# A change to a kernel

A Trainium2 kernel in raw Bass. Each change is traced through the code before it is run; then its result is given, and at the end why.

## The inputs

From the reference program:

~~~python
D_MODEL = 1024
BATCH = 1
SEQ = 256
DEPTH = 2
DEC_BATCH = 8
DEC_SEQ = 1
PAST_LEN = 2048
PAGE_SIZE = 128
N_META = 16
D_A = D_MODEL // 2
S5_GROUP = 16
S5_GROUPS = D_A // S5_GROUP
S5_STATE = 64
DT_MIN = 1e-3
DT_MAX = 1e-1
D_B = D_MODEL // 2
RW_HEAD = 64
RW_HEADS = D_B // RW_HEAD
LORA_W = 64
LORA_A = 64
LORA_G = 128
GN_EPS = 64e-5
P_RW = 3 * D_B + LORA_W + LORA_A + LORA_G
P_IN = D_A + P_RW + 2 * D_MODEL
D_FF = 2816
N_EXPERTS = 8
TOP_K = 2
D_EXPERT = 3584
N_DENSE = (DEPTH + 1) // 2
N_MOE = DEPTH // 2
RMS_EPS = 1e-6
kernel_name = 'hybrid_gated_s5_rwkv7_moe_step'
~~~

The reference program's inputs, by name, type and shape:

~~~text
x_prompt: float32 [1, 256, 1024]
x_sample: float32 [8, 1, 1024]
state_s5_re: float32 [2, 8, 32, 64]
state_s5_im: float32 [2, 8, 32, 64]
state_rwkv: float32 [2, 8, 8, 64, 64]
state_shift: float32 [2, 8, 1792]
meta_tokens: float32 [16, 1024]
norm_mix: float32 [2, 1024]
w_in: float32 [2, 1024, 4352]
s5_lam_re: float32 [2, 32, 64]
s5_lam_im: float32 [2, 32, 64]
s5_log_dt: float32 [2, 32]
s5_b_re: float32 [2, 32, 64, 16]
s5_b_im: float32 [2, 32, 64, 16]
s5_c_re: float32 [2, 32, 16, 64]
s5_c_im: float32 [2, 32, 16, 64]
s5_d: float32 [2, 512]
s5_glu1: float32 [2, 512, 1024]
s5_glu2: float32 [2, 512, 1024]
rw_mu: float32 [2, 1792]
rw_w0: float32 [2, 512]
rw_w_up: float32 [2, 64, 512]
rw_a0: float32 [2, 512]
rw_a_up: float32 [2, 64, 512]
rw_g_up: float32 [2, 128, 512]
rw_k_k: float32 [2, 512]
rw_k_a: float32 [2, 512]
rw_r_k: float32 [2, 8, 64]
rw_gn_g: float32 [2, 512]
rw_gn_b: float32 [2, 512]
rw_w_bo: float32 [2, 512, 1024]
w_out: float32 [2, 1024, 1024]
norm_ffn: float32 [2, 1024]
ffn_w1: float32 [1, 1024, 2816]
ffn_w3: float32 [1, 1024, 2816]
ffn_w2: float32 [1, 2816, 1024]
moe_router: float32 [1, 1024, 8]
moe_w1: float32 [1, 8, 1024, 3584]
moe_w3: float32 [1, 8, 1024, 3584]
moe_w2: float32 [1, 8, 3584, 1024]
norm_final: float32 [1024]
~~~

## The kernel

This version passes the check below. Parts that the changes do not touch are left out, as marked.

~~~python
import math
from contextlib import ExitStack
import numpy as np
import concourse.bass as bass
from concourse import mybir
ALU = mybir.AluOpType
ACT = mybir.ActivationFunctionType
AX = mybir.AxisListType
F32 = mybir.dt.float32
I32 = mybir.dt.int32
U32 = mybir.dt.uint32
F32R = mybir.dt.float32r
P = 128
DEPTH = 2
D = 1024
DC = D // P
N_META = 16
TP = 272
NS = 8
T = TP + NS
# ... lines 21 to 25 left out
NK = TP // L4
LEVELS = 8
XW = 1 + NK + NS
# ... lines 29 to 33 left out
PIN = DA + PRW + 2 * D
CIN = PIN // P
DFF = 2816
# ... lines 37 to 48 stand in the diff
FIRST_CHUNK = TP % CH
CHUNKS = [slice(FIRST_CHUNK + CH * c, FIRST_CHUNK + CH * (c + 1)) for c in range(TP // CH)]
NCH = len(CHUNKS)
# ... lines 52 to 67 left out
SLOT = 2048
RING = 7
WIN_TILES = [2] * 15 + [1] * 4
S_WIN, S_GLU, S_WBO, S_WOUT = len(WIN_TILES), 4, 2, 4
# ... lines 72 to 79 stand in the diff
PV = {}
_at = 0
for _n, _w in (("norm_mix", DC), ("norm_ffn", DC), ("d", CA), ("mu", CR), ("w0", CB), ("a0", CB),
# ... lines 83 to 87 left out
TWO_PI = 2 * math.pi
C1 = 6.28125
C2 = float(np.float32(TWO_PI - C1))
# ... lines 91 to 110 stand in the diff
        def sb(name, shape, dt=F32):
            return ctx.enter_context(nc.sbuf_tensor(name, shape, dt))
        def sem(name):
            return ctx.enter_context(nc.semaphore(name))
        arena = sb("arena", [P, 29472])
        arena_at = nc.sbuf_base - 4 * 29472
        def half(name, at, *shape):
            return nc.alloc_sbuf_tensor_at(name, [P, *shape], F32R, offset=arena_at + 4 * at).ap()
        ring = sb("ring", [P, RING, SLOT])
        ring_at = nc.sbuf_base - 4 * RING * SLOT
# ... lines 121 to 123 left out
        ident = sb("ident", [P, P])
        before = sb("before", [P, P])
# ... lines 126 to 147 left out
        token_i, row_i = sb("token_i", [P, 1], I32), sb("row_i", [P, NJ], I32)
        ids = sb("ids", [P, 10])
        pools = [ctx.enter_context(nc.psum_tensor(f"bank{i}", [P, 512], F32)) for i in range(8)]
        def ar(at, *shape):
            n = 1
            for s in shape:
                n *= s
            v = arena[:, at:at + n]
            if len(shape) == 1:
                return v
            names = "abcd"[:len(shape)]
            return v.rearrange(f"p ({' '.join(names)}) -> p {' '.join(names)}",
                               **{k: s for k, s in zip(names[1:], shape[1:])})
# ... lines 161 to 196 left out
        fw_hi = [half(f"fw_hi{i}", at, SLOT) for i, at in enumerate((23232, 25280, 27328, 0))]
        route = ar(14560, 12, 3, E)
        w_lo = [nc.alloc_sbuf_tensor_at(f"w_lo{i}", [P, SLOT], F32R, offset=ring_at + 4 * SLOT * i).ap() for i in range(RING)]
        he = ar(12288, DC, CAP)
# ... lines 201 to 213 stand in the diff
                 "y5_done", "lora_ps", "lora_in", "lora_out", "exps", "z_ready", "kk_sq", "kk_ps", "kk_norm", "cum_ready",
                 "bonus_in", "bonus_ps", "bonus_out", "fm_ready", "glu_ps", "glu_value_ps", "glu_sig", "glu_out",
                 "tok_ps", "tok_out", "s_tok_ps", "s_tok_out",
# ... lines 217 to 223 left out
                 "count_out", "sel_ready", "rows_stored", "list_out", "row_scaled", "row_out", "got", "y_cleared", "y_row_out", "y_last_out", "y_row_stored", "y_loaded", "y_sum", "gt_ps", "he_out",
                 "st_ps", "st_out", "sel_ps", "sel_out", "eup_silu", "eup_act", "et_ps", "et_out", "em_ps",
# ... lines 226 to 234 stand in the diff
            return slot(MIX_AT[l] + S_WIN - HELD + 1 + i)
        def unit(u_, engine):
            return S[f"unit{u_}_{engine}"]
        def room(l, unit, i, n=1):
            k = ROOM * unit + i
            if unit < 2:
                at = held(l, k // 8)[:, k % 8 * 256:(k % 8 + n) * 256]
            else:
                k -= 2 * ROOM
                at = ar(4480 + 256 * k if k < 8 else 7840 + 256 * (k - 8), 256 * n)
            return at.rearrange("p (f t) -> p f t", f=CB * n)
        def tokens(l, m, j):
            k = 2 * ROOM + 2 * j
            if m:
                at = ar(13056 + 512 * j, 512)
            else:
                at = held(l, k // 8)[:, k % 8 * 256:(k % 8 + 2) * 256]
# ... lines 252 to 275 left out
        def _(sp):
            sp.dma_start(lam[:], a["lam"]).then_inc(S["lam_in"], 16)
            sp.dma_start(ones[:], a["ones"]).then_inc(S["ones_in"], 16)
            for i in range(2):
                q = slice(4 * i, 4 * i + 4)
                sp.dma_start(x[:, q], a["x"][:, q]).then_inc(S[f"x_in{i}"], 16)
            for t, n in FIRST:
                sp.dma_start(t[:], a[n]).then_inc(S["first_in"], 16)
            for s in range(RING):
                sp.dma_start(ring[:, s, :], a["wstream"][s]).then_inc(slot_in[s], 16)
# ... lines 286 to 305 stand in the diff
                sp.dma_start(a["y"][:, q], h[:, q, N_META:T]).then_inc(S["y_stored"], 16)
            sp.wait_ge(S["y_stored"], 64)
        @block.gpsimd
        def _(pool):
            def gather(i):
                pool.wait_ge(S["rows_stored"], 48)
                pool.wait_ge(S["list_out"], i + 1)
                pool.indirect_dma_start(h_got[0:CAP], None, a["tokens"], bass.IndirectOffsetOnAxis(token_i[0:CAP, 0:1].bitcast(U32), 0))\
                    .then_inc(S["got"], 16)
            def scatter(i):
                pool.wait_ge(S["y_cleared"], 16 * (i // E + 1))
                pool.wait_ge(S["y_row_out"], i + 1)
# ... lines 318 to 322 left out
            def one_pass(p):
# ... lines 324 to 330 left out
                pool.wait_ge(S["y_row_stored"], 16 * NJ * (i0 + E))
                for m, (t0, nt) in enumerate(M_TILES):
                    q = slice(CAP + 2 * (t0 - N_META), CAP + 2 * (t0 - N_META + nt))
                    pool.dma_start(y_got[0:nt, m], a["parts"][q].rearrange("(t j) d -> t j d", j=2)).then_inc(S["y_loaded"], 16)
            def next_pass(p):
                pool.wait_ge(S["y_loaded"], p * 48)
                pool.dma_start(a["parts"][CAP:Y_ROWS], a["zeros"]).then_inc(S["y_cleared"], 16)
                one_pass(p)
            for l in range(DEPTH):
# ... lines 340 to 346 left out
                if l == 0:
                    pool.dma_start(a["parts"][CAP:Y_ROWS], a["zeros"]).then_inc(S["y_cleared"], 16)
# ... lines 349 to 375 left out
        def _(pe):
            def mm(out, lhsT, rhs, start=True, stop=True, **k):
                return nc.tensor.matmul(out, lhsT, rhs, start=start, stop=stop, **k)
            def products(out, pairs, done, release=False):
                for i, (w, r) in enumerate(pairs):
                    ins = mm(out, w, r, i == 0, i == len(pairs) - 1)
                    if i == 0 and release:
                        ins.then_inc(S["weights_used"], 1)
                if done is not None:
                    ins.then_inc(S[done], 1)
            def give_back():
                pe.nop().then_inc(S["weights_used"], 1)
            def arrived(n):
                pe.wait_ge(slot_in[n % RING], 16 * (n // RING + 1))
            def norm(i):
                for c in range(DC):
                    pe.wait_ge(S["norm_sq"], DC * i + c + 1)
                    last = mm(pools[0][:, 0:wide(i >= 3)], ones[:], squares(i)[:, c, own(i >= 3)], c == 0, c == DC - 1)
                    if c == 0 and i in (1, 3):
                        last.then_inc(S["weights_used"], 1)
                last.then_inc(S["norm_ps"], 1)
            def proj_tile(l, n, at):
# ... lines 398 to 403 left out
                if n == 0:
                    for k in range(DC):
                        pe.wait_ge(S["h_ready"], 2 * l * DC + k + 1)
                        last = mm(pools[0][:, 0:T], w[:, j, k, :], h[:, k, :], k == 0, k == DC - 1)
                        if k == 0 and l:
                            last.then_inc(S["weights_used"], 1)
# ... lines 410 to 434 left out
            def inputs(l, half_):
# ... lines 436 to 440 left out
                for i in range(2):
                    aa = 2 * half_ + i
                    for c in range(2):
                        at = (2 * i + c) * (NK + NS)
# ... lines 445 to 453 left out
            def y5_tile(l, aa):
# ... lines 455 to 466 left out
                for i in range(L4):
                    lo, n = (i * NK, NK) if i < 3 else (3 * NK, NK + NS)
                    for c in range(2):
                        for b in range(4):
                            j = 4 * aa + b
                            src = xs[:, j, c, 0:NK] if i < 3 else xs[:, j, c, 1:XW]
# ... lines 473 to 475 left out
            def glu_half(l, n, c):
                s = MIX_AT[l] + S_WIN + n // 2
                bank = glu_bank(n, c)
# ... lines 479 to 543 left out
            def s_tokens(l, j):
                bank = 5
# ... lines 546 to 549 left out
                src = (z[:, 8:12, :], beta_e, chi_e)[j]
# ... lines 551 to 578 left out
            def s_state(l):
# ... lines 580 to 586 left out
                for f in range(CB):
                    for par in range(2):
                        last = mm(pools[7][half_(par), f * N:(f + 1) * N], s_tok[1][t, f, par, :], s_u[t, f, par, :],
                                  False, True, skip_group_check=True)
# ... lines 591 to 616 left out
            def token_rows(l, m, j):
                bank = ((5, 5, 5), (1, 3, 5))[m][j]
# ... lines 619 to 626 left out
                src = (z[:, 8:12, :], beta_e, chi_e)[j]
# ... lines 628 to 755 left out
            def samples_rows(l, i):
# ... lines 757 to 761 left out
                for j, row in enumerate((0, 32)):
                    for f in range(CB):
                        src = (sm[:, f, :, 0], z[:, 8 + f, TP:T], beta_e[:, f, TP:T], chi_e[:, f, TP:T])[2 * i + j]
# ... lines 765 to 873 left out
            def finish_rwkv(l):
                pe.wait_ge(S["o_out"], 2 * (l + 1))
                pe.wait_ge(S["so_out"], CB * (l + 1))
                pe.nop().then_inc(S["weights_used"], S_GLU + HELD - 1)
# ... lines 878 to 916 left out
            def mix(l):
                norm(2 * l)
                at, n = [], 0
# ... lines 920 to 946 left out
            def split_products(out, w, r, start, stop, release=False):
                (wh, wl), (rh, rl) = w, r
                first = mm(out, wh, rh, start, False)
                if release:
                    first.then_inc(S["weights_used"], 1)
# ... lines 952 to 986 left out
            def routing():
# ... lines 988 to 1003 left out
                for m, (t0, nt) in enumerate(M_TILES):
                    o = pools[2][0:nt, m * E:(m + 1) * E]
                    for mp in range(m):
                        mm(o, ones[:, 0:nt], chosen[:, mp, 1:E + 1], mp == 0, False)
                    mm(o, before[0:nt, 0:nt], chosen[0:nt, m, 1:E + 1], m == 0, True)
                for m, (t0, nt) in enumerate(M_TILES):
                    last = mm(pools[2][:, 3 * E:4 * E], ones[0:nt, :], chosen[0:nt, m, 1:E + 1], m == 0, m == 2)
                last.then_inc(S["count_ps"], 1)
            def turn_gathered(k):
                for half_ in range(2):
# ... lines 1014 to 1020 stand in the diff
                if n == 0:
                    pe.wait_ge(S["y_sum"], k * 3 + 3)
# ... lines 1023 to 1029 stand in the diff
                return slice(GT * k, GT * k + GT)
            def combine_last(k):
                pe.wait_ge(S["sel_out"], k * NJ + NJ)
                pe.wait_ge(S["y_last_out"], k + 1)
                pe.wait_ge(S["em_out"], k * 2 * DC + DC)
                for half_ in range(2):
                    for j in range(NJ):
                        for c in range(4):
                            last = mm(pools[LAST_BANKS[half_][c]][:, 0:TM], y_row[quarter(c), j, half_ * P:(half_ + 1) * P],
                                      sel_t[quarter(c), j, :], j == 0, j == NJ - 1)
# ... lines 1040 to 1046 stand in the diff
                    last.then_inc(S["sel_ps"], 1)
            def list_slots(i):
                pe.wait_ge(S["sel_ready"], i + 1)
# ... lines 1050 to 1112 stand in the diff
                with pe.Fori(0, E - 1) as e:
                    expert(e + i0)
                expert(i0 + (E - 1), p)
                combine_last(p)
            def experts():
# ... lines 1118 to 1121 left out
                with pe.If(npass > 1):
                    with pe.Fori(1, npass) as p:
# ... lines 1124 to 1135 left out
        def _(ac):
            def fn(out, in_, func, **k):
                return nc.scalar.activation(out, in_, func, **k)
            def ffn_rounded(n):
                k = FFN_AT + n
                ac.wait_ge(slot_in[k % RING], 16 * (k // RING + 1))
                fn(fw_hi[n % 4], slot(k), ACT.Identity).then_inc(S["ffn_hi"], 1)
            def norm(i):
# ... lines 1144 to 1158 left out
                fn(rstd[:, 0, own(i >= 3)], pools[0][:, 0:wide(i >= 3)], ACT.Sqrt, scale=1.0 / D, bias=eps[:, 0:1]).then_inc(S["norm_rt"], 1)
            def proj_out(l, n):
                ac.wait_ge(S["proj_ps"], CIN * l + n + 1)
                src = pools[n % 3][:, 0:T]
# ... lines 1163 to 1174 left out
            def inputs(l, half_):
                ac.wait_ge(S["f_ps"], 2 * l + half_ + 1)
                for b in range(4):
                    src = pools[4 + b][:, 0:4 * (NK + NS)].rearrange("p (a c k) -> p a c k", a=2, c=2)
                    fn(xs[:, 8 * half_ + b:8 * half_ + b + 5:4, :, 1:XW], src, ACT.Identity).then_inc(S["f_out"], 1)
            def mix(l):
# ... lines 1181 to 1202 left out
                for i in range(3):
                    for f in range(CB):
                        k = 4 * i + f
                        ac.wait_ge(S["lora_ps"], 3 * CB * l + k + 1)
                        src = pools[4 + k % 4][:, 0:T]
# ... lines 1208 to 1225 left out
                fn(kr[:, :, 1, :], cum, ACT.Exp, scale=-math.exp(-0.5)).then_inc(S["exps"], 1)
                ac.wait_ge(S["exps"], 3 * l + 1)
                fn(beta_e, chi_e, ACT.Exp, scale=-math.exp(-0.5)).then_inc(S["exps"], 1)
                fn(kr[:, :, 0, :], cum_x, ACT.Exp, scale=-math.exp(-0.5)).then_inc(S["exps"], 1)
# ... lines 1230 to 1239 left out
                fn(rstd[:, 0, own(l)], pools[4][:, 0:wide(l)], ACT.Sqrt, scale=1.0 / N, bias=eps[:, 1:2]).then_inc(S["o_std"], 1)
            def copied(done, of, n, out, in_):
                ac.wait_ge(of, n)
                fn(out, in_, ACT.Identity).then_inc(done, 1)
# ... lines 1244 to 1286 left out
            def outputs(l, m):
                ac.wait_ge(S["o_ps"], 2 * l + m + 1)
                for c in range(2):
                    fn(o_t[:, :, CHUNKS[2 * m + c]], quad(4 * m + 1 + 2 * c, 1), ACT.Identity).then_inc(S["o_act"], 1)
# ... lines 1291 to 1356 left out
            def ffn():
                norm(1)
                for g in range(DC // 2):
                    ac.wait_ge(S["h_ready"], DC + 2 * g + 2)
                    fn(h_hi[:, 2 * g:2 * g + 2], h_f[:, 2 * g:2 * g + 2], ACT.Identity).then_inc(S["h_hi_out"], 1)
                for n in range(AHEAD, S_FUP + S_FDOWN + AHEAD):
                    m = n - AHEAD
                    if m < CF:
                        ac.wait_ge(S["up_ps"], m + 1)
                        fn(silu_s[:, m % 2, :], pools[2 * (m % 2)][:, 0:T], ACT.Silu).then_inc(S["up_silu"], 1)
                    if n < S_FUP + S_FDOWN:
                        if n >= 4:
                            ac.wait_ge(S["weights_used"], FFN_AT + n - 3)
                        ffn_rounded(n)
                    if m < CF:
                        ac.wait_ge(S["act_ready"], m + 1)
                        fn(act_hi[:, m, :], act_f[:, m % 2, :], ACT.Identity).then_inc(S["act_hi_out"], 1)
            def routing():
                norm(3)
                for m, (t0, nt) in enumerate(M_TILES):
                    for half_ in range(2):
                        n = 2 * m + half_
                        ac.wait_ge(S["ht_ps"], n + 1)
                        fn(h_tok[0:nt, m, 512 * half_:512 * half_ + 512], pools[4 + n % 4][0:nt, :], ACT.Identity)\
                            .then_inc(S["ht_out"], 1)
                    ac.wait_ge(S["ht_out"], 2 * m + 2)
                    ac.dma_start(a["tokens"][t0 - N_META:t0 - N_META + nt], h_tok[0:nt, m]).then_inc(S["rows_stored"], 16)
                ac.wait_ge(S["gates_in"], 1)
                fn(route[:, 6, :, 0:2], route[:, 5, :, 0:2], ACT.Sigmoid).then_inc(S["gates_out"], 1)
            def used(i, n):
                ac.wait_ge(S["weights_used"], i * S_EXPERT + (S_DENSE + n))
# ... lines 1388 to 1427 stand in the diff
                    expert(e + i0)
                expert(i0 + (E - 1), p)
# ... lines 1430 to 1436 stand in the diff
                ac.wait_ge(S["n_ready"], 1)
                npass = ac.value_load(n_int[0:1, 0:1], min_val=1, max_val=3)
                with ac.If(npass > 1):
                    with ac.Fori(1, npass) as p:
# ... lines 1441 to 1454 left out
        def _(dve):
# ... lines 1456 to 1563 left out
            def scan(l):
# ... lines 1565 to 1578 left out
                for k, src, dst, n in levels:
# ... lines 1580 to 1582 left out
                    t0, t1 = (t[:, :, :, 0:n] for t in scan_t)
# ... lines 1584 to 1591 left out
                v.nop().then_inc(S["scan_done"], 1)
# ... lines 1593 to 1599 left out
            def mix(l):
# ... lines 1601 to 1696 left out
                v.nop().then_inc(S["x_ready"], 1)
# ... lines 1698 to 1911 left out
            def ffn():
# ... lines 1913 to 1915 left out
                at = PV["norm_ffn"][0]
# ... lines 1917 to 1948 left out
                v.nop().then_inc(S["x_ready"], 1)
            def routing():
# ... lines 1951 to 1954 left out
                v.tensor_copy(row_i[:], ids[:, 6:6 + NJ]).then_inc(S["row_out"], 1)
# ... lines 1956 to 1979 left out
                for m in range(3):
                    stt(out=table[:, m, 1:E + 1, 2], in0=route[:, 8, m], scalar=ids[:, 3 + m:4 + m], in1=table[:, m, 1:E + 1, 2],
                        op0=ALU.mult, op1=ALU.add)
                    ins = ts(table[:, m, 1:E + 1, 1], table[:, m, 1:E + 1, 1], ids[:, m:m + 1], None, ALU.mult)
# ... lines 1984 to 1991 left out
                dve.wait_ge(S["count_ps"], 1)
                for m, (t0, nt) in enumerate(M_TILES):
# ... lines 1994 to 2000 stand in the diff
                step(ts(route[:, 11, 0, 2:3], route[:, 11, 0, 0:1], 2 * CAP + 0.5, None, ALU.is_gt))
                step(tt(route[:, 11, 0, 1:2], route[:, 11, 0, 1:2], route[:, 11, 0, 2:3], ALU.add))
                v.tensor_copy(n_int[:], route[:, 11, 0, 1:2]).then_inc(S["n_ready"], 1)
            def select(e):
                for m, (t0, nt) in enumerate(M_TILES):
                    v.tensor_scalar(sel[0:nt, m, :], iota[0:nt, 0:CAP], place[0:nt, m, bass.ds(e, 1)],
                                    chosen[0:nt, m, bass.ds(e, 1)], ALU.is_equal, ALU.mult)
# ... lines 2008 to 2018 stand in the diff
                dve.wait_ge(S["y_loaded"], p * 48 + 48)
                for m, (t0, nt) in enumerate(M_TILES):
                    v.tensor_tensor(y_got[0:nt, m, 0], y_got[0:nt, m, 0], y_got[0:nt, m, 1], ALU.add).then_inc(S["y_sum"], 1)
            def combined(k, n, chunk, bank):
                dve.wait_ge(S["em_ps"], k * 2 * DC + (n + 1))
# ... lines 2024 to 2054 stand in the diff
                tokens_out(i0)
                if first:
                    count_passes()
                    dve.wait_ge(S["n_ready"], 1)
                    passes.append(dve.value_load(n_int[0:1, 0:1], min_val=1, max_val=3))
                with dve.Fori(0, E - 1) as e:
# ... lines 2061 to 2065 left out
            def experts():
                one_pass(0, 0, True)
                npass = passes[0]
                with dve.If(npass > 1):
                    with dve.Fori(1, npass) as p:
                        v.tensor_scalar(place, place, float(CAP), None, ALU.subtract).then_inc(S["place_moved"], 1)
                        dve.wait_ge(S["place_moved"], p)
                        one_pass(p, p * E)
                v.memset(w_slot, 0.0).then_inc(S["x_ready"], 1)
# ... lines 2075 to 2106 left out
def _slot(parts):
    out = np.zeros((P, SLOT), np.float32)
    at = 0
# ... lines 2110 to 2116 left out
def _stream(i):
    slots = []
    for l in range(DEPTH):
        n = 0
        cols = [*range(CA, CA + CR), *range(CA), *range(CA + CR, CIN)]
        for k in WIN_TILES:
            slots.append(_slot([_tile(i["w_in"][l], c) for c in cols[n:n + k]]))
            n += k
        for n in range(0, DC, 2):
            slots.append(_slot([_tile(i[w][l], n + j) for j in range(2) for w in ("s5_glu1", "s5_glu2")]))
        for n in range(0, DC, 4):
            slots.append(_slot([_tile(i["rw_w_bo"][l], n + j) for j in range(4)]))
        for n in range(0, DC, 2):
            slots.append(_slot([_tile(i["w_out"][l], n + j) for j in range(2)]))
        if l == 0:
            for n in range(CF):
                slots.append(_slot([_tile(i[w][0], n) for w in ("ffn_w1", "ffn_w3")]))
            blocks = [_tile(i["ffn_w2"][0], n)[:, k] for n in range(DC) for k in range(CF)]
            for b in range(0, len(blocks), 16):
# ... lines 2136 to 2152 stand in the diff
    a["pv"] = np.concatenate([_cols(i[names[k]].reshape(DEPTH, -1)) for k in PV], 2)
    a["nfin"] = _cols(i["norm_final"])
    def states(v):
        return _cols(v.reshape(DEPTH, G5 * S5P)).reshape(P, DEPTH * JT)
    a["lam"] = np.stack([states(i["s5_lam_re"]), states(i["s5_lam_im"]),
                         states(np.repeat(i["s5_log_dt"][:, :, None], S5P, 2))], 1)
    a["x0"] = np.stack([_cols(i[k].reshape(DEPTH, NS, -1)).transpose(0, 1, 3, 2) for k in ("state_s5_re", "state_s5_im")], 2)
    a["s0"] = i["state_rwkv"].reshape(DEPTH, NS, CB, 2, N, N).transpose(0, 3, 5, 2, 1, 4).reshape(DEPTH, P, CB, NS, N)
    a["shift0"] = _cols(i["state_shift"]).transpose(0, 1, 3, 2)
    a["router"] = i["moe_router"][0].reshape(DC, P, E).transpose(1, 0, 2)
# ... lines 2163 to 2184 left out
def kernel(**inputs):
# ... lines 2186 to 2193 left out
    a["parts"] = nc.dram_tensor("parts_dram", (Y_ROWS, D), F32, kind="Internal").ap()
# ... lines 2195 to 2197 left out
~~~

## The check

Each version is built for the chip and then run in the instruction-level simulator with its race detector on. The run must end, and the outputs must be finite and agree with the reference within bounds. A version can fail by a data race, a semaphore race, a deadlock, NaN or inf, wrong values, a read of memory that it has not written, or a refusal by the build. The simulator fills memory that was never written with NaN and refuses most reads of bytes that still belong to an earlier tile.

## Change 1, to the kernel above

~~~diff
--- before.py
+++ after.py
@@ -37,12 +37,15 @@
 CF = DFF // P
 E = 8
 DE = 3584
-FW = 512
-NG = DE // FW
 CAP = 96
 GT = 32
 NJ = CAP // GT
-WC = FW // 4
+NQ = P // GT
+SG = 2
+WC = DE // SG // NQ
+NB = DE // NQ // P
+SB = (3, 4)
+DQ = D // NQ
 TM = T - N_META
 M_TILES = [(N_META, 128), (N_META + 128, 128), (TP, NS)]
 CH = 64
@@ -72,8 +75,11 @@
 S_MIX = S_WIN + S_GLU + S_WBO + S_WOUT
 S_FUP, S_FDOWN = CF, DC * CF // 16
 S_DENSE = 2 * S_MIX + S_FUP + S_FDOWN
-S_EXPERT = 6 * NG
-assert S_DENSE % RING == 0 and S_EXPERT % RING == 0
+ESLOT = NQ * WC
+ERING = RING * SLOT // ESLOT
+S_UP, S_DOWN = 2 * SG * DC, DE * D // P // ESLOT
+S_EXPERT = S_UP + S_DOWN
+assert S_DENSE % RING == 0 and S_EXPERT % ERING == 0 and S_DOWN * ESLOT * P == DE * D
 MIX_AT = [0, S_MIX + S_FUP + S_FDOWN]
 FFN_AT = S_MIX
 AHEAD = 3
@@ -91,20 +97,18 @@
 C3 = TWO_PI - C1 - C2
 ROUND = 12582912.0
 PI_IN = 3.1415925
-def expert_slots():
-    order = []
-    for g in range(NG):
-        order += [("w1", g, 0), ("w1", g, 1), ("w3", g, 0), ("w3", g, 1)]
-        if g >= 2:
-            order += [("w2", g - 2, 0), ("w2", g - 2, 1)]
-    return order + [("w2", g, i) for g in (NG - 2, NG - 1) for i in range(2)]
-ORDER = expert_slots()
-SLOT_OF = {k: n for n, k in enumerate(ORDER)}
-assert len(ORDER) == S_EXPERT
-TURN = {SLOT_OF["w3", g, 1] + 2: g for g in range(NG)}
-TURN_SEL, LIST, TURN_GATHERED = 10, 14, SLOT_OF["w3", NG - 1, 1]
-COMBINE = {28 + i: (2 * i, 2 * i + 1) for i in range(4)}
-LAST_BANKS = ((0, 1, 6, 7), (2, 3, 4, 5))
+def up_slot(s, kind, q):
+    return (2 * s + kind) * DC + q
+def down_at(c, q):
+    b = NQ * c + q
+    n = ESLOT // DQ
+    return S_UP + b // n, b % n * DQ
+LIST = up_slot(0, 1, 4)
+TURN_0 = up_slot(1, 0, 2)
+TURN_1, TURN_SEL, TURN_GATHERED = 6, 8, 12
+COMBINE = {16 + i: (2 * i, 2 * i + 1) for i in range(4)}
+LISTED = DQ
+LAST_BANKS = ((3, 4, 5, 0), (1, 2, 6, 7))
 Y_ROWS = CAP + 2 * TM
 def build(nc, a, debug=None):
     with ExitStack() as ctx:
@@ -201,13 +205,13 @@
         chosen, place = (ar(14336 + 30 * i, 3, E + 2) for i in range(2))
         table = ar(14400, 3, E + 2, 3)
         w_col, w_slot = ar(14496, 3, 3), ar(14508, NJ)
-        row_f = ar(14512, NJ)
+        row_f, listed = ar(14512, NJ), ar(14516, NJ, 4)
         h_tok, y_got = ar(14848, 3, D), ar(14848, 3, 2, D)
         sel, sel_t = ar(20992, 3, CAP), ar(21280, NJ, TM)
         h_got = ar(22080, D)
         y_row = ar(23104, NJ, D // 4)
-        act_e, sil_e = ar(23872, NJ * P), ar(24256, NJ * P)
-        at = ar(24640, 2, NJ, P)
+        act_e, sil_e = ar(0, NJ, SG * WC), ar(2688, NJ, WC)
+        at = ar(4032, NB, NJ, P)
         names = ["x_in0", "x_in1", "ones_in", "first_in", "consts", "small_w", "s0_in", "shift_out", "s5_copied", "s5_out", "rw_out", "y_stored",
                  "norm_sq", "norm_ps", "norm_rt", "h_ready", "x_ready", "disc_exp", "disc_ang",
                  "proj_ps", "proj_out", "place_moved", "lam_in", "bpow_out", "cpow_out", "bl_ps", "bl_out", "g_ps", "g_out", "f_ps", "f_out", "scan_done", "y5_ps", "y5_mix",
@@ -226,9 +230,14 @@
                  "em_out", "weights_used", "dve_step", "n_ready"]
         S = {n: sem(n) for n in names}
         slot_in = [sem(f"slot_in{i}") for i in range(RING)]
+        eslot_in = slot_in + [sem(f"eslot_in{i}") for i in range(RING, ERING)]
+        eslot_from = [16 * S_DENSE // RING] * RING + [0] * (ERING - RING)
         block = ctx.enter_context(nc.Block())
         def slot(n):
             return ring[:, n % RING, :]
+        rooms = ring.rearrange("p r n -> p (r n)")
+        def eslot(n):
+            return rooms[:, n % ERING * ESLOT:n % ERING * ESLOT + ESLOT]
         def squares(i):
             return sq_2 if i == 2 else sq
         def held(l, i):
@@ -286,20 +295,28 @@
                 if s == 1:
                     for t, n in CONSTS:
                         sp.dma_start(t[:], a[n]).then_inc(S["consts"], 16)
-            with sp.Fori(1, (S_DENSE + E * S_EXPERT) // RING) as r:
+            with sp.Fori(1, S_DENSE // RING) as r:
                 for s in range(RING):
                     sp.wait_ge(S["weights_used"], r * RING + (s - RING + 1))
                     sp.dma_start(ring[:, s, :], a["wstream"][bass.ds(r * RING + s, 1)].rearrange("o p n -> (o p) n"))\
                         .then_inc(slot_in[s], 16)
+            for s in range(ERING):
+                sp.wait_ge(S["weights_used"], S_DENSE - RING + ((s + 1) * ESLOT - 1) // SLOT + 1)
+                sp.dma_start(eslot(s), a["estream"][s]).then_inc(eslot_in[s], 16)
+            with sp.Fori(1, E * S_EXPERT // ERING) as r:
+                for s in range(ERING):
+                    sp.wait_ge(S["weights_used"], r * ERING + (S_DENSE + s - ERING + 1))
+                    sp.dma_start(eslot(s), a["estream"][bass.ds(r * ERING + s, 1)].rearrange("o p n -> (o p) n"))\
+                        .then_inc(eslot_in[s], 16)
             sp.wait_ge(S["n_ready"], 1)
             npass = sp.value_load(n_int[0:1, 0:1], min_val=1, max_val=3)
             with sp.If(npass > 1):
                 with sp.Fori(1, npass) as p:
-                    with sp.Fori(0, E * S_EXPERT // RING) as r:
-                        for s in range(RING):
-                            sp.wait_ge(S["weights_used"], p * (E * S_EXPERT) + r * RING + (S_DENSE + s - RING + 1))
-                            sp.dma_start(ring[:, s, :], a["wstream"][bass.ds(r * RING + (S_DENSE + s), 1)]
-                                         .rearrange("o p n -> (o p) n")).then_inc(slot_in[s], 16)
+                    with sp.Fori(0, E * S_EXPERT // ERING) as r:
+                        for s in range(ERING):
+                            sp.wait_ge(S["weights_used"], p * (E * S_EXPERT) + r * ERING + (S_DENSE + s - ERING + 1))
+                            sp.dma_start(eslot(s), a["estream"][bass.ds(r * ERING + s, 1)].rearrange("o p n -> (o p) n"))\
+                                .then_inc(eslot_in[s], 16)
             for i in range(4):
                 q = slice(2 * i, 2 * i + 2)
                 sp.wait_ge(S["h_ready"], 4 * DC + 2 * i + 2)
@@ -1014,7 +1031,7 @@
                     pe.wait_ge(S["got"], k * 16 + 16)
                     for j in range(4):
                         n = 4 * half_ + j
-                        last = nc.tensor.transpose(pools[6 + half_][:, j * CAP:(j + 1) * CAP], h_got[0:CAP, n * P:(n + 1) * P],
+                        last = nc.tensor.transpose(pools[3 + half_][:, j * CAP:(j + 1) * CAP], h_got[0:CAP, n * P:(n + 1) * P],
                                                    ident[0:CAP, 0:CAP])
                     last.then_inc(S["gt_ps"], 1)
             def combine_parts(k, n):
@@ -1023,7 +1040,7 @@
                 if n >= 2:
                     pe.wait_ge(S["em_out"], k * 2 * DC + (n - 1))
                 for m, (t0, nt) in enumerate(M_TILES):
-                    last = nc.tensor.transpose(pools[6 + n % 2][:, t0 - N_META:t0 - N_META + nt], y_got[0:nt, m, 0, n * P:(n + 1) * P],
+                    last = nc.tensor.transpose(pools[3 + n % 2][:, t0 - N_META:t0 - N_META + nt], y_got[0:nt, m, 0, n * P:(n + 1) * P],
                                                ident[0:nt, 0:nt])
                 last.then_inc(S["em_ps"], 1)
             def quarter(k):
@@ -1040,7 +1057,7 @@
                             if j == NJ - 1:
                                 last.then_inc(S["em_ps"], 1)
             def turn_sel(k):
-                for j, bank in enumerate((6, 7, 3)):
+                for j, bank in enumerate((3, 4, 5)):
                     for m, (t0, nt) in enumerate(M_TILES):
                         for c in range(4):
                             last = mm(pools[bank][quarter(c), t0 - N_META:t0 - N_META + nt], sel[0:nt, m, quarter(j)], ident[0:nt, 0:nt])
@@ -1050,63 +1067,77 @@
                 if not isinstance(i, int) or i:
                     pe.wait_ge(S["row_out"], i + 1)
                     pe.wait_ge(S["st_out"], i)
+                    pe.wait_ge(S["y_row_out"], i)
                 for m, (t0, nt) in enumerate(M_TILES):
                     for j in range(NJ + 1):
                         for c in range(4 if j < NJ else NJ):
-                            last = mm(pools[3][quarter(c), 320 + 4 * j:323 + 4 * j], sel[0:nt, m, quarter(j if j < NJ else c)], w_col[0:nt, m, :],
+                            last = mm(pools[7][quarter(c), LISTED + 4 * j:LISTED + 4 * j + 3], sel[0:nt, m, quarter(j if j < NJ else c)], w_col[0:nt, m, :],
                                       m == 0 and j == 0, m == 2, skip_group_check=True)
                 last.then_inc(S["st_ps"], 1)
+            def expert_arrived(i, n):
+                pe.wait_ge(eslot_in[n % ERING], (i * (S_EXPERT // ERING) + (n // ERING + 1)) * 16 + eslot_from[n % ERING])
+            def up_products(i, s, kind, q):
+                n = up_slot(s, kind, q)
+                expert_arrived(i, n)
+                w = eslot(n).rearrange("p (k m) -> p k m", k=NQ)
+                for j in range(NJ):
+                    for k in range(NQ):
+                        last = mm(pools[NJ * kind + j][quarter(k), 0:WC], he[:, q, quarter(j)], w[:, k, :], q == 0, q == DC - 1)
+                last.then_inc(S["weights_used"], 1)
+            def turn_act(i, s):
+                pe.wait_ge(S["eup_act"], i * (SG * NJ) + (s + 1) * NJ)
+                b0 = SB[0] * s
+                for j in range(NJ):
+                    for b in range(SB[s]):
+                        last = nc.tensor.transpose(pools[NJ * (1 - s) + j][:, b * P:(b + 1) * P], act_e[:, j, (b0 + b) * P:(b0 + b + 1) * P],
+                                                   ident[:])
+                    last.then_inc(S["et_ps"], 1)
+            def down_products(i, c):
+                b, part = c // NQ, c % NQ
+                if c == 0:
+                    pe.wait_ge(S["y_row_out"], i + 1)
+                if c == NQ * SB[0]:
+                    pe.wait_ge(S["et_out"], i * (SG * NJ) + SG * NJ)
+                for q in (0, NQ - 1):
+                    if down_at(c, q)[1] == 0 or q and down_at(c, q)[1] < q * DQ:
+                        expert_arrived(i, down_at(c, q)[0])
+                for t in range(NJ):
+                    for q in range(NQ):
+                        n, at_ = down_at(c, q)
+                        last = mm(pools[6 + t // 2][quarter(q), t % 2 * DQ:t % 2 * DQ + DQ], at[:, b, t, quarter(part)],
+                                  eslot(n)[:, at_:at_ + DQ], c == 0 and t != 1, c == NB * NQ - 1, skip_group_check=True)
+                if any(down_at(c, q)[1] + DQ == ESLOT for q in range(NQ)):
+                    last.then_inc(S["weights_used"], 1)
             def expert(i, last_of=None):
-                for n, (kind, g, part) in enumerate(ORDER):
-                    pe.wait_ge(slot_in[n % RING], (i * (S_EXPERT // RING) + (S_DENSE // RING + n // RING + 1)) * 16)
-                    if n == 0:
-                        pe.wait_ge(S["he_out"], i * 2 + 2)
-                    if kind == "w1" and part == 0:
-                        pe.wait_ge(S["eup_silu"], i * NG + (g + 1))
-                    if kind == "w3" and part == 0:
-                        pe.wait_ge(S["eup_act"], i * NG + (g + 1))
-                    if kind != "w2":
-                        w = slot(n).rearrange("p (k m) -> p k m", k=4)
-                        for c in range(4):
-                            q = 4 * part + c
-                            for j in range(NJ):
-                                for k in range(4):
-                                    last = mm(pools[0 if kind == "w1" else 1][quarter(k), j * WC:(j + 1) * WC], he[:, q, quarter(j)],
-                                              w[:, c, k * WC:(k + 1) * WC], q == 0 and j == 0, q == DC - 1, skip_group_check=True)
-                    else:
-                        if part == 0:
-                            pe.wait_ge(S["et_out"], i * NG + (g + 1))
-                            if g == 0:
-                                pe.wait_ge(S["y_row_out"], i + 1)
-                        w = slot(n).rearrange("p (j m) -> p j m", j=2)
-                        for j in range(2):
-                            b = 2 * part + j
-                            for t in range(NJ):
-                                for k in range(4):
-                                    last = mm(pools[4 + t // 2][quarter(k), t % 2 * 256:t % 2 * 256 + 256], at[:, g % 2, t, quarter(b)],
-                                              w[:, j, k * 256:(k + 1) * 256], g == 0 and b == 0 and t != 1, g == NG - 1 and b == 3,
-                                              skip_group_check=True)
-                    last.then_inc(S["weights_used"], 1)
-                    if n in TURN:
-                        gt = TURN[n]
-                        pe.wait_ge(S["eup_act"], i * NG + (gt + 2))
-                        if gt:
-                            pe.wait_ge(S["et_out"], i * NG + gt)
-                        for t in range(NJ):
-                            last = nc.tensor.transpose(pools[2][:, t * P:(t + 1) * P], act_e[:, t * P:(t + 1) * P], ident[:])
-                        last.then_inc(S["et_ps"], 1)
+                pe.wait_ge(S["he_out"], i * 2 + 2)
+                for s in range(SG):
+                    for kind in range(2):
+                        if s:
+                            if kind == 0:
+                                pe.wait_ge(S["eup_silu"], i * (SG * NJ) + NJ)
+                            else:
+                                pe.wait_ge(S["et_out"], i * (SG * NJ) + NJ)
+                        for q in range(DC):
+                            up_products(i, s, kind, q)
+                            n = up_slot(s, kind, q)
+                            if n == LIST and last_of is None:
+                                list_slots(i + 1)
+                            if n == TURN_0:
+                                turn_act(i, 0)
+                for c in range(NB * NQ):
+                    down_products(i, c)
+                    if c == TURN_1:
+                        turn_act(i, 1)
                     if last_of is None:
-                        if n == LIST:
-                            list_slots(i + 1)
-                        if n == TURN_GATHERED:
+                        if c == TURN_GATHERED:
                             turn_gathered(i + 1)
                     else:
-                        if n == TURN_SEL:
+                        if c == TURN_SEL:
                             turn_sel(last_of)
-                        for c in COMBINE.get(n, ()):
-                            if n == 28:
-                                pe.wait_ge(S["sel_out"], last_of * NJ + NJ)
-                            combine_parts(last_of, c)
+                        if c == min(COMBINE):
+                            pe.wait_ge(S["sel_out"], last_of * NJ + NJ)
+                        for n in COMBINE.get(c, ()):
+                            combine_parts(last_of, n)
             def one_pass(p, i0):
                 list_slots(i0)
                 turn_gathered(i0)
@@ -1388,40 +1419,42 @@
             def gather_turned(k):
                 for half_ in range(2):
                     ac.wait_ge(S["gt_ps"], k * 2 + (half_ + 1))
-                    fn(he[:, 4 * half_:4 * half_ + 4, :], pools[6 + half_][:, 0:4 * CAP].rearrange("p (c s) -> p c s", c=4),
+                    fn(he[:, 4 * half_:4 * half_ + 4, :], pools[3 + half_][:, 0:4 * CAP].rearrange("p (c s) -> p c s", c=4),
                        ACT.Identity).then_inc(S["he_out"], 1)
             def row_out(i, done):
                 used(i, 0)
                 for j in range(NJ):
-                    ins = fn(y_row[:, j], pools[4 + j // 2][:, j % 2 * 256:j % 2 * 256 + 256], ACT.Identity, scale=w_slot[:, j:j + 1])
+                    ins = fn(y_row[:, j], pools[6 + j // 2][:, j % 2 * DQ:j % 2 * DQ + DQ], ACT.Identity, scale=w_slot[:, j:j + 1])
                 ins.then_inc(S[done], 1)
             def weight_out(i):
-                ac.wait_ge(S["st_ps"], i + 1)
+                ac.wait_ge(S["list_out"], i + 1)
                 ac.wait_ge(S["y_row_out"], i + 1)
-                fn(w_slot[:, :], pools[3][:, 320:320 + 4 * NJ:4], ACT.Identity).then_inc(S["st_out"], 1)
+                fn(w_slot[:, :], listed[:, :, 0], ACT.Identity).then_inc(S["st_out"], 1)
             def sel_out(k):
-                for j, bank in enumerate((6, 7, 3)):
+                for j, bank in enumerate((3, 4, 5)):
                     ac.wait_ge(S["sel_ps"], k * NJ + (j + 1))
                     fn(sel_t[:, j], pools[bank][:, 0:TM], ACT.Identity).then_inc(S["sel_out"], 1)
-            def silu_out(i, g):
-                used(i, SLOT_OF["w1", g, 1] + 1)
-                ac.wait_ge(S["eup_act"], i * NG + (g + 1))
-                fn(sil_e, pools[0][:, 0:NJ * WC], ACT.Silu).then_inc(S["eup_silu"], 1)
-            def turned_out(i, g):
-                ac.wait_ge(S["et_ps"], i * NG + (g + 1))
-                fn(at[:, g % 2], pools[2][:, 0:NJ * P].rearrange("p (t b) -> p t b", t=NJ), ACT.Identity).then_inc(S["et_out"], 1)
+            def silu_out(i, s):
+                used(i, up_slot(s, 0, DC - 1) + 1)
+                ac.wait_ge(S["eup_act"], i * (SG * NJ) + s * NJ)
+                for j in range(NJ):
+                    fn(sil_e[:, j], pools[j][:, 0:WC], ACT.Silu).then_inc(S["eup_silu"], 1)
+            def turned_out(i, s):
+                for j in range(NJ):
+                    ac.wait_ge(S["et_ps"], i * (SG * NJ) + (s * NJ + j + 1))
+                    src = pools[NJ * (1 - s) + j][:, 0:SB[s] * P].rearrange("p (b t) -> p b t", b=SB[s])
+                    fn(at[:, SB[0] * s:SB[0] * s + SB[s], j], src, ACT.Identity).then_inc(S["et_out"], 1)
             def expert(i, last_of=None):
                 row_out(i, "y_row_out")
                 weight_out(i)
                 silu_out(i, 0)
-                for g in range(1, NG):
-                    silu_out(i, g)
-                    turned_out(i, g - 1)
-                    if g == 3 and last_of is not None:
-                        sel_out(last_of)
+                turned_out(i, 0)
+                silu_out(i, 1)
+                turned_out(i, 1)
                 if last_of is None:
                     gather_turned(i + 1)
-                turned_out(i, NG - 1)
+                else:
+                    sel_out(last_of)
             def one_pass(p, i0):
                 gather_turned(i0)
                 with ac.Fori(0, E - 1) as e:
@@ -1430,7 +1463,6 @@
                 ac.wait_ge(S["st_out"], i0 + E)
                 row_out(i0 + E, "y_last_out")
             def experts():
-                nc.scalar.nop().then_inc(S["eup_silu"], 1)
                 ac.wait_ge(S["count_out"], 1)
                 ac.wait_ge(S["rows_stored"], 48)
                 one_pass(0, 0)
@@ -1994,7 +2026,6 @@
                     v.tensor_copy(place[0:nt, m, 1:E + 1], pools[2][0:nt, m * E:(m + 1) * E])
                 step(v.tensor_reduce(route[:, 11, 0, 0:1], pools[2][:, 3 * E:4 * E], AX.X, ALU.max))
                 v.nop().then_inc(S["count_out"], 1)
-                v.nop().then_inc(S["eup_act"], 1)
             def count_passes():
                 tt, ts = v.tensor_tensor, v.tensor_scalar
                 step(ts(route[:, 11, 0, 1:2], route[:, 11, 0, 0:1], CAP + 0.5, 1.0, ALU.is_gt, ALU.add))
@@ -2008,11 +2039,12 @@
                 v.tensor_copy(w_col, table[:, :, bass.ds(e, 1), :].rearrange("p m o j -> p m (o j)")).then_inc(S["sel_ready"], 1)
             def tokens_out(i):
                 dve.wait_ge(S["st_ps"], i + 1)
-                v.tensor_copy(token_i[0:CAP], pools[3][0:CAP, 321 + 4 * NJ:322 + 4 * NJ]).then_inc(S["list_out"], 1)
+                v.tensor_copy(listed, pools[7][:, LISTED:LISTED + 4 * NJ].rearrange("p (j c) -> p j c", c=4))
+                v.tensor_copy(token_i[0:CAP], pools[7][0:CAP, LISTED + 4 * NJ + 1:LISTED + 4 * NJ + 2]).then_inc(S["list_out"], 1)
             def rows_out(i):
-                dve.wait_ge(S["st_ps"], i + 1)
+                dve.wait_ge(S["list_out"], i + 1)
                 dve.wait_ge(S["y_row_stored"], i * 16 * NJ + 16 * NJ)
-                v.tensor_scalar(row_f, pools[3][:, 322:322 + 4 * NJ:4], 4.0, ids[:, 9:10], ALU.mult, ALU.add).then_inc(S["row_scaled"], 1)
+                v.tensor_scalar(row_f, listed[:, :, 2], 4.0, ids[:, 9:10], ALU.mult, ALU.add).then_inc(S["row_scaled"], 1)
                 dve.wait_ge(S["row_scaled"], i + 1)
                 v.tensor_tensor(row_i[:], row_f, ids[:, 6:6 + NJ], ALU.max).then_inc(S["row_out"], 1)
             def parts_sum(p):
@@ -2024,31 +2056,23 @@
                 v.tensor_tensor(x[:, chunk, N_META:T], x[:, chunk, N_META:T], pools[bank][:, 0:TM], ALU.add).then_inc(S["em_out"], 1)
             def combine_out(k, slot_):
                 for n in COMBINE[slot_]:
-                    combined(k, n, n, 6 + n % 2)
-            def act_out(i, g):
-                dve.wait_ge(S["eup_silu"], i * NG + (g + 2))
-                dve.wait_ge(S["weights_used"], i * S_EXPERT + (S_DENSE + SLOT_OF["w3", g, 1] + 1))
-                v.tensor_tensor(act_e, sil_e, pools[1][:, 0:NJ * WC], ALU.mult).then_inc(S["eup_act"], 1)
+                    combined(k, n, n, 3 + n % 2)
+            def act_out(i, s):
+                dve.wait_ge(S["weights_used"], i * S_EXPERT + (S_DENSE + up_slot(s, 1, DC - 1) + 1))
+                for j in range(NJ):
+                    dve.wait_ge(S["eup_silu"], i * (SG * NJ) + (s * NJ + j + 1))
+                    v.tensor_tensor(act_e[:, j, s * WC:(s + 1) * WC], sil_e[:, j], pools[NJ + j][:, 0:WC], ALU.mult).then_inc(S["eup_act"], 1)
             def expert(e, i, last_of=None):
-                act_out(i, 0)
                 rows_out(i)
                 if last_of is None:
                     select(e + 2)
+                    tokens_out(i + 1)
+                act_out(i, 0)
                 act_out(i, 1)
-                act_out(i, 2)
-                if last_of is None:
-                    tokens_out(i + 1)
-                act_out(i, 3)
-                act_out(i, 4)
-                if last_of is None:
-                    act_out(i, 5)
-                else:
+                if last_of is not None:
                     parts_sum(last_of)
-                    combine_out(last_of, 28)
-                    act_out(i, 5)
-                    for n in (29, 30, 31):
+                    for n in COMBINE:
                         combine_out(last_of, n)
-                act_out(i, 6)
             def one_pass(p, i0, first=False):
                 v.memset(w_slot, 0.0)
                 select(1)
@@ -2136,17 +2160,23 @@
                 slots.append(_slot(blocks[b:b + 16]))
     slots = np.stack(slots)
     assert slots.shape[0] == S_DENSE
-    up = [i[w][0].reshape(E, 2, 4, P, NG, FW).transpose(0, 4, 1, 3, 2, 5).reshape(E, NG, 2, P, SLOT) for w in ("moe_w1", "moe_w3")]
-    down = i["moe_w2"][0].reshape(E, NG, 2, 2, P, D).transpose(0, 1, 2, 4, 3, 5).reshape(E, NG, 2, P, SLOT)
-    experts = np.empty((E, S_EXPERT, P, SLOT), np.float32)
-    parts = {"w1": up[0], "w3": up[1], "w2": down}
-    for n, (kind, g, part) in enumerate(ORDER):
-        experts[:, n] = parts[kind][:, g, part]
-    return np.concatenate([slots, experts.reshape(E * S_EXPERT, P, SLOT)])
+    return slots
+def _experts(i):
+    up = [i[w][0].reshape(E, DC, P, SG, NQ, WC).transpose(0, 3, 1, 2, 4, 5).reshape(E, SG, DC, P, ESLOT) for w in ("moe_w1", "moe_w3")]
+    at = np.arange(NB * P)
+    feature = at // WC * (NQ * WC) + at % WC + WC * np.arange(NQ)[:, None]
+    rows = feature.reshape(NQ, NB, P).transpose(1, 0, 2).reshape(NB * NQ, P)
+    down = i["moe_w2"][0][:, rows].reshape(E, NB * NQ, P, NQ, DQ).transpose(0, 1, 3, 2, 4).reshape(E, S_DOWN, ESLOT // DQ, P, DQ)
+    out = np.empty((E, S_EXPERT, P, ESLOT), np.float32)
+    for s in range(SG):
+        for kind in range(2):
+            out[:, up_slot(s, kind, 0):up_slot(s, kind, DC - 1) + 1] = up[kind][:, s]
+    out[:, S_UP:] = down.transpose(0, 1, 3, 2, 4).reshape(E, S_DOWN, P, ESLOT)
+    return out.reshape(E * S_EXPERT, P, ESLOT)
 def layout(inputs):
     i = {k: np.asarray(v) for k, v in inputs.items()}
     a = _constants()
-    a["wstream"] = _stream(i)
+    a["wstream"], a["estream"] = _stream(i), _experts(i)
     a["x"] = _cols(np.concatenate([i["meta_tokens"], i["x_prompt"][0], i["x_sample"][:, 0]])).transpose(0, 2, 1)
     names = {"norm_mix": "norm_mix", "norm_ffn": "norm_ffn", "d": "s5_d", "mu": "rw_mu", "w0": "rw_w0", "a0": "rw_a0",
              "k_k": "rw_k_k", "k_a": "rw_k_a", "r_k": "rw_r_k", "gn_g": "rw_gn_g", "gn_b": "rw_gn_b"}
~~~

### Trace

1. Hunks in order.
- Constants: FW/NG go. NQ=4, SG=2, WC=3584/2/4=448, NB=7, SB=(3,4), DQ=256.
- Slots: ESLOT=1792, ERING=14336/1792=8, S_UP=32, S_DOWN=16, S_EXPERT=48; new schedule LIST=12, TURN_0=18, TURN_1=6, TURN_SEL=8, TURN_GATHERED=12, COMBINE 16..19.
- Arena: `listed` at 14516; act_e 0..2688, sil_e 2688..4032, `at` 4032..6720.
- Semaphores and stream: `eslot_in`, `eslot_from`, `eslot`; the SP loops for the experts read `estream`.
- PE: gathered, parts and sel turns move to banks 3-5, list to bank 7 columns 256.., up products to banks 0-5, down to 6-7.
- ACT and DVE: new silu, turn and act counts; priming nops on eup_silu and eup_act go.
- Host: `_experts` builds `estream`.

2. Do slot indices cover everything once? `down_at` has b=4c+q up to 111, seven blocks per slot, so 16 slots. S_DENSE = 2·29+22+11 = 91, and 91%7=0; 48%8=0. The arrival test: `down_at(c, q)[1] == 0 or q and down_at(c, q)[1] < q * DQ`. At c=0, q=0 has offset 0, so slot 32 is awaited. At c=1, b=4..7, q=3 has offset 0, slot 33. At c=3, b=12..15, q=3 has b%7=1, 256<768, slot 34. Every new slot inside a group is caught at q=0 or q=3. Each slot end falls in exactly one c, giving 16 increments, 48 per expert.

3. Is the ring handoff safe? `eslot(s)` first waits for 91-7+((s+1)*1792-1)//2048+1: s=0 gives 85, s=1 gives 86, s=6 and s=7 give 91. That covers each old slot under its bytes, and for s<7 the old user of slot_in[s]. The base `16 * S_DENSE // RING` is 208, equal to 13 loads of 16; PE then waits 208+16 for n=0. The eighth semaphore starts from 0. Refill r=1, s=0 waits 91+1; pass 1, r=0, s=0 waits 384+91-7=468, which is slot 376 consumed, the former holder. One load per semaphore is in flight, as the Trainium skill's DMA page asks.

4. Does the host layout match the products? Up: feature = s·1792+k·448+w, output in quarter k, act_e column s·448+w. `feature = at // WC * (NQ * WC) + at % WC + WC*q` inverts it. Rows are ordered c = 4b+part, matching `at[:, b, t, quarter(part)]`. Turn 0 takes columns 0..383, turn 1 takes 384..895; all are written by then, because half 1 starts at 448 and half 0 already holds 384..447. The match is exact.

5. Up banks, expert i. Kind 0 writes 0-2, kind 1 writes 3-5. For s=1 kind 0 PE waits `eup_silu` 6i+3, so ACT has read 0-2. TURN_0 at n=18 waits `eup_act` 6i+3, so DVE has read 3-5, then transposes into 3-5. s=1 kind 1 waits `et_out` 6i+3. Turn 1 into 0-2 waits `eup_act` 6i+6, which follows silu of those banks. c=12 waits `et_out` 6i+6, so 0-2 are free for expert i+1. Widths are 448, 384 and 512 fp32, each within one bank.

6. Do the counts begin right without the nops? `silu_out(0,0)` waits eup_act 0; act_out waits eup_silu 1,2,3; turned_out waits et_ps 1,2,3. Six per expert each. At i=7 the ends are 48. They agree.

7. Bank 7 shares list and down results. Could row_out still be reading it? list_slots(i+1) waits `y_row_out` i+1, and row_out(i) is the reader. Could tokens_out still read when down starts? DVE order is tokens_out(i+1), act_out(i,0); PE has awaited eup_act 6i+3 before down. The skill's VectorE queue is strict FIFO, and this increment is attached to a later DVE instruction that starts after the held pipe drains. Start flags: the j=0 product clears each quadrant and later columns find clear bits, so overwrite then add. At c=0 t=2 clears bank 7 bits, but the list was copied to `listed`.

8. `v.tensor_copy(listed, pools[7][:, LISTED:LISTED + 4 * NJ]...)` reads column 3 of each group, which no list product writes. Is it unwritten PSUM? The router token turn fills `pools[4 + n % 4][0:nt, :]`; n=2,3 fill banks 6 and 7, all 128 partitions, 512 columns. The PSUM page says first_mm clears bits and not data, so the values are old and finite, and nobody reads `listed[..., 3]`. The same fill covers row_out(0), which reads banks 6 and 7 with w_slot zero.

9. `listed` reuse: tokens_out(i+1) overwrites it after list_slots(i+1), which waited st_out i+1 (weight_out(i) read) and row_out i+2 (the initial one plus rows_out(0..i)). Its own DVE reader waits list_out i+1. That closes.

10. Can the new DVE order lock up? rows_out(i) waits y_row_stored 48(i+1), needing scatter(i), then y_row_out i+1, then ACT row_out(i), which needs only expert i-1 finished. Then select raises sel_ready to i+2, PE reaches n=12, list_slots raises st_ps, and tokens_out proceeds to act_out, which PE needs only at n=16 onward. Pool must scatter(i) before gather(i+1); those lines are left out, but the old rows_out-before-tokens_out chain required it too. No cycle shows.

11. Buffers: sil_e rewriting waits eup_act; act_e half 1 and turn 0's columns are disjoint; `at` blocks 3..6 are written while c<12 reads 0..2. h_got is turned before the next list on PE. he is rewritten only after gt_ps, past all up products.

12. Last expert: c=8 turn_sel uses 3-5, free since eup_act 6i+6; ACT's sel_out follows turned_out. c=16 waits sel_out before combine_parts uses 3 and 4, DVE reading `3 + n % 2`. combine_last uses all eight banks after y_last_out and em_out; bank 5 is covered by sel_out, 0-2 by et_out. The next pass's list waits sel_ready, raised by DVE after its combined reads.

13. First accesses: list_slots(0) writes bank 7 after ACT's token copies: the sigmoid gates follow them on ACT, and the selected weights that raise sel_ready depend on those gates, though some of those DVE lines are left out. Arena 0..6720 now takes act_e, sil_e, `at`; an outstanding state store from there would race, but the lines that place and await such stores are left out. Operands: one PSUM input for act_out, copies with 3-D patterns, all legal.

14. Forecast: no printed line yields a fault. The riskiest new access is the list in bank 7 beside down products; the eup_act wait before TURN_0, with tokens_out ahead of it on DVE, closes it. What remains open is the reused arena start and hidden orderings, so a pass is the more likely result.

Verdict before the run: it passes the check (chance of passing: 76 in 100).

### Result

The version passed the check. It also gave the right result on a Trainium2 chip.

## Why change 1 passed

A near version failed with a data race:

~~~text
PsumBankConflict: PSUM bank conflict (core 0): DVE READ(bank7) and the earlier Activation READ(bank7) both use PSUM bank 7, partitions 0-31, and nothing orders them: the earlier instruction is Activation instruction #430 and engine DVE is only synchronized with Activation instructions through #429.
Prior Instruction I-11926 : ACT Activation wait:S[y_row_out]>=R[Activation_tmp_11922] out=[dt.float32@arena_set+14508:[[29472, 128], [1, 3]]] in=[dt.float32@bank7_set+256:[[512, 128], [4, 3]], 0, 1, 0] func=ActivationFunctionType.Identity  update:S[st_out]++1
[cut]
~~~

From that version to this one:

~~~diff
--- before.py
+++ after.py
@@ -206,5 +206,5 @@
         table = ar(14400, 3, E + 2, 3)
         w_col, w_slot = ar(14496, 3, 3), ar(14508, NJ)
-        row_f = ar(14512, NJ)
+        row_f, listed = ar(14512, NJ), ar(14516, NJ, 4)
         h_tok, y_got = ar(14848, 3, D), ar(14848, 3, 2, D)
         sel, sel_t = ar(20992, 3, CAP), ar(21280, NJ, TM)
@@ -1428,7 +1428,7 @@
                 ins.then_inc(S[done], 1)
             def weight_out(i):
-                ac.wait_ge(S["st_ps"], i + 1)
+                ac.wait_ge(S["list_out"], i + 1)
                 ac.wait_ge(S["y_row_out"], i + 1)
-                fn(w_slot[:, :], pools[7][:, LISTED:LISTED + 4 * NJ:4], ACT.Identity).then_inc(S["st_out"], 1)
+                fn(w_slot[:, :], listed[:, :, 0], ACT.Identity).then_inc(S["st_out"], 1)
             def sel_out(k):
                 for j, bank in enumerate((3, 4, 5)):
@@ -2040,9 +2040,10 @@
             def tokens_out(i):
                 dve.wait_ge(S["st_ps"], i + 1)
+                v.tensor_copy(listed, pools[7][:, LISTED:LISTED + 4 * NJ].rearrange("p (j c) -> p j c", c=4))
                 v.tensor_copy(token_i[0:CAP], pools[7][0:CAP, LISTED + 4 * NJ + 1:LISTED + 4 * NJ + 2]).then_inc(S["list_out"], 1)
             def rows_out(i):
-                dve.wait_ge(S["st_ps"], i + 1)
+                dve.wait_ge(S["list_out"], i + 1)
                 dve.wait_ge(S["y_row_stored"], i * 16 * NJ + 16 * NJ)
-                v.tensor_scalar(row_f, pools[7][:, LISTED + 2:LISTED + 2 + 4 * NJ:4], 4.0, ids[:, 9:10], ALU.mult, ALU.add).then_inc(S["row_scaled"], 1)
+                v.tensor_scalar(row_f, listed[:, :, 2], 4.0, ids[:, 9:10], ALU.mult, ALU.add).then_inc(S["row_scaled"], 1)
                 dve.wait_ge(S["row_scaled"], i + 1)
                 v.tensor_tensor(row_i[:], row_f, ids[:, 6:6 + NJ], ALU.max).then_inc(S["row_out"], 1)
~~~

The easiest break was two engines reading the list in bank 7 with nothing between them. The message and the Trainium skill's PSUM page agree that ACT and DVE reads of one bank and quadrant conflict.

In the near version `weight_out` read `pools[7][:, LISTED:LISTED + 4 * NJ:4]`. The message shows that read: ACT #430, bank 7 offset 256, step 4, count 3. Its cut text does not name the DVE read; it is likely `rows_out(i)`, which waited only `st_ps` and `y_row_stored`. The latter follows `y_row_out`, raised by `row_out` just before `weight_out`, which fits "only synchronized with Activation instructions through #429".

Now DVE alone reads the list from PSUM: `v.tensor_copy(listed, ...)` in `tokens_out`. `weight_out` waits `list_out` and reads `listed` in SBUF, and `rows_out` reads `listed` too. ACT's remaining bank 7 read, in `row_out(i)`, precedes `tokens_out(i+1)` because `list_slots(i+1)` waits `pe.wait_ge(S["y_row_out"], i)` with its argument i+1.

In the kernel before the change both engines read `pools[3]`, but DVE ran `act_out(i, 0)` before `rows_out(i)`. Its `eup_silu` wait, i*NG+2 with one priming nop, is met by `silu_out(i, 0)`, queued on ACT after `weight_out(i)`.

The trace in hindsight. The forecast was right. Steps 7 and 9 came nearest: they order `row_out` and protect `listed`, but no step asks whether ACT and DVE could read the list in bank 7 together, and step 14 ranks the down products as riskiest.

Step 7, "starts after the held pipe drains", is false: by the VectorE page's `held()` model `act_out` is not held, since all these operands start in quadrant 0.

Step 10, "PE needs only at n=16 onward", is false: n=16 waits `eup_silu`; PE's first wait on `act_out(i, 0)` is at `TURN_0`, n=18.

The other numbers recount correctly. Steps 8, 10 and 13 rested partly on left-out lines. The clean run shows no fault from the reused arena start or the hidden orderings.

To carry over. When a change reorders an engine's queue or moves a small PSUM result to another bank, list every ACT and DVE read of that bank and find the semaphore that orders each pair, reads against reads included. Copying the result once to SBUF and making the other engine wait for that copy leaves a single engine reading it from PSUM.
